# A change to a kernel

A Trainium2 kernel in raw Bass for eight cores. Each change is traced through the code before it is run; then its result is given, and at the end why.

## The inputs

From the reference program:

~~~python
D_MODEL = 1024
BATCH = 8
SEQ = 2048
DEPTH = 1
DEC_BATCH = 32
DEC_SEQ = 16
S5_GROUP = 16
S5_GROUPS = 32
S5_WIDTH = S5_GROUP * S5_GROUPS
S5_STATE = 64
LRU_WIDTH = D_MODEL
LRU_HEADS = 16
LRU_HEAD_DIM = LRU_WIDTH // LRU_HEADS
LRU_C = 8.0
CONV_W = 4
IN_COLS = 2 * S5_WIDTH + 2 * LRU_WIDTH + 2 * D_MODEL
EPS = 1e-6
DT_MIN = 1e-3
DT_MAX = 1e-1
def setup_inputs(seed: int = 0) -> dict:
    key = jax.random.key(seed)
    ks = jax.random.split(key, 32)
    f = jnp.float32
    nrm = lambda k, s, sc: sc * jax.random.normal(k, s, f)
    x_prompt = nrm(ks[0], (BATCH, SEQ, D_MODEL), 1.0)
    x_sample = nrm(ks[1], (DEC_BATCH, DEC_SEQ, D_MODEL), 1.0)
    state_s5 = nrm(ks[2], (DEPTH, DEC_BATCH, S5_GROUPS, S5_STATE, 2), 0.3)
    state_lru = nrm(ks[3], (DEPTH, DEC_BATCH, LRU_WIDTH), 0.5)
    state_conv = nrm(ks[4], (DEPTH, DEC_BATCH, CONV_W - 1, LRU_WIDTH), 1.0)
    ln_gain = 1.0 + nrm(ks[5], (DEPTH, D_MODEL), 0.05)
    w_in = nrm(ks[6], (DEPTH, D_MODEL, IN_COLS), D_MODEL ** -0.5)
    s5_lambda_re = -0.5 * jnp.exp(nrm(ks[7], (DEPTH, S5_GROUPS, S5_STATE), 0.05))
    s5_lambda_im = (math.pi * jnp.arange(S5_STATE, dtype=f)[None, None, :]
                    + nrm(ks[8], (DEPTH, S5_GROUPS, S5_STATE), 0.02))
    s5_log_dt = jax.random.uniform(ks[9], (DEPTH, S5_GROUPS), f,
                                   math.log(DT_MIN), math.log(DT_MAX))
    s5_b_re = nrm(ks[10], (DEPTH, S5_GROUPS, S5_STATE, S5_GROUP), (2.0 * S5_GROUP) ** -0.5)
    s5_b_im = nrm(ks[11], (DEPTH, S5_GROUPS, S5_STATE, S5_GROUP), (2.0 * S5_GROUP) ** -0.5)
    s5_c_re = nrm(ks[12], (DEPTH, S5_GROUPS, S5_GROUP, S5_STATE), S5_STATE ** -0.5)
    s5_c_im = nrm(ks[13], (DEPTH, S5_GROUPS, S5_GROUP, S5_STATE), S5_STATE ** -0.5)
    s5_d = nrm(ks[14], (DEPTH, S5_GROUPS, S5_GROUP), 1.0)
    w_glu = nrm(ks[15], (DEPTH, S5_WIDTH, S5_WIDTH), S5_WIDTH ** -0.5)
    b_glu = nrm(ks[16], (DEPTH, S5_WIDTH), 0.01)
    conv_w = nrm(ks[17], (DEPTH, CONV_W, LRU_WIDTH), CONV_W ** -0.5)
    conv_b = nrm(ks[18], (DEPTH, LRU_WIDTH), 0.01)
    lru_wa = nrm(ks[19], (DEPTH, LRU_HEADS, LRU_HEAD_DIM, LRU_HEAD_DIM), LRU_HEAD_DIM ** -0.5)
    lru_ba = nrm(ks[20], (DEPTH, LRU_HEADS, LRU_HEAD_DIM), 0.01)
    lru_wx = nrm(ks[21], (DEPTH, LRU_HEADS, LRU_HEAD_DIM, LRU_HEAD_DIM), LRU_HEAD_DIM ** -0.5)
    lru_bx = nrm(ks[22], (DEPTH, LRU_HEADS, LRU_HEAD_DIM), 0.01)
    a_c = jax.random.uniform(ks[23], (DEPTH, LRU_WIDTH), f, 0.9, 0.999)
    a_base = a_c ** (1.0 / LRU_C)
    lru_lambda = jnp.log(a_base) - jnp.log1p(-a_base)
    w_pa = nrm(ks[24], (DEPTH, S5_WIDTH, D_MODEL), S5_WIDTH ** -0.5)
    w_pb = nrm(ks[25], (DEPTH, LRU_WIDTH, D_MODEL), LRU_WIDTH ** -0.5)
    w_out = nrm(ks[26], (DEPTH, D_MODEL, D_MODEL), D_MODEL ** -0.5)
    final_gain = 1.0 + nrm(ks[27], (D_MODEL,), 0.05)
    return {'x_prompt': x_prompt, 'x_sample': x_sample, 'state_s5': state_s5,
            'state_lru': state_lru, 'state_conv': state_conv, 'ln_gain': ln_gain,
            'w_in': w_in, 's5_lambda_re': s5_lambda_re, 's5_lambda_im': s5_lambda_im,
            's5_log_dt': s5_log_dt, 's5_b_re': s5_b_re, 's5_b_im': s5_b_im,
            's5_c_re': s5_c_re, 's5_c_im': s5_c_im, 's5_d': s5_d, 'w_glu': w_glu,
            'b_glu': b_glu, 'conv_w': conv_w, 'conv_b': conv_b, 'lru_wa': lru_wa,
            'lru_ba': lru_ba, 'lru_wx': lru_wx, 'lru_bx': lru_bx, 'lru_lambda': lru_lambda,
            'w_pa': w_pa, 'w_pb': w_pb, 'w_out': w_out, 'final_gain': final_gain}
~~~

## The kernel

This version passes the check below. Parts that the changes do not touch are left out, as marked.

~~~python
import numpy as np
import concourse.bass as bass
import concourse.mybir as mybir
from concourse.bass_utils import run_bass_kernel_spmd
F32 = mybir.dt.float32
BF16 = mybir.dt.bfloat16
I32 = mybir.dt.int32
AF = mybir.ActivationFunctionType
ALU = mybir.AluOpType
NCORES = 8
D = 1024
NTOK = 2048 + 64
NT, HB, NU = 704, 352, 3
NC = NT // 8
NPC = 80
NBLK, NPAIR = 17, 9
RING, AHEAD = 8, 6
NXR = 12
PAD, GB = 4, 358
NG = 2 * NT + 2 * GB
NCP = NC
TWO_PI = float(2 * np.pi)
KZ, KC, K1, K8, NK = 0, 8, 8, 15, 16
FV_CW, FV_CB, FV_BA, FV_BX, FV_LAM, FV_BG, FV_LNG, NFV = 0, 32, 40, 48, 56, 64, 68, 76
class Arena:
    def __init__(self, ap, off=0):
        self.ap = ap
        self.off = off
    def take(self, shape, dt=F32):
        n = int(np.prod(shape[1:]))
        words = (n + 1) // 2 if dt == BF16 else n
        assert self.off + words <= self.ap.shape[1], (self.off, words, self.ap.shape)
        v = self.ap[:, self.off:self.off + words]
        self.off += words
        if dt != F32:
            v = v.bitcast(dt)
        if len(shape) == 3:
            v = v.rearrange("p (a b) -> p a b", b=shape[2])
        elif len(shape) == 4:
            v = v.rearrange("p (a b c) -> p a b c", b=shape[2], c=shape[3])
        return v
class Chain:
    def __init__(self, eng, sem):
        self.eng, self.sem, self.n, self.prior = eng, sem, 0, None
    def ready(self):
        if self.prior is not None:
            self.eng.wait_ge(*self.prior)
        return self.eng
    def put(self, ins, sem=None):
        if sem is None:
            self.n += 1
            ins.then_inc(self.sem, 1)
            self.prior = (self.sem, self.n)
        else:
            ins.then_inc(sem, 1)
            self.prior = (sem, 1)
def plan():
    for p in range(3):
        yield "norm", p, 0
    yield "ua", 0, 0
    yield "ua", 1, 0
    yield "norm", 3, 1
    yield "ua", 2, 0
    yield "ua", 3, 0
    yield "shin", 0, 0
    yield "za", 0, 0
    yield "za", 1, 0
    yield "norm", 4, 1
    yield "za", 2, 0
    yield "za", 3, 0
    yield "norm", 5, 1
    for i in range(4):
        yield "ua", i, 1
    yield "shin", 0, 1
    yield "norm", 6, 2
    yield "norm", 7, 2
    for q in range(4):
        yield "bct", q, 0
    yield "kv", 0, 0
    yield "z", 0, 0
    for q in range(4):
        yield "toep", q, 0
    yield "norm", 8, 2
    for i in range(4):
        yield "za", i, 1
    yield "z", 1, 0
    for i in range(4):
        yield "ua", i, 2
    yield "shin", 0, 2
    yield "y", 0, 0
    for i in range(4):
        yield "za", i, 2
    yield "z", 0, 1
    yield "y", 1, 0
    yield "shout", 0, 0
    yield from zbs(0, 6)
    yield "z", 1, 1
    yield "y", 0, 1
    yield from zbs(6, 10)
    yield "glu", 0, 0
    yield "z", 0, 2
    yield "y", 1, 1
    yield "shout", 0, 1
    yield from zbs(10, 15)
    yield "z", 1, 2
    yield "y", 0, 2
    yield from zbs(15, 20)
    yield "glu", 0, 1
    yield "y", 1, 2
    yield "shout", 0, 2
    yield from zbs(20, 24)
    for j in range(9):
        if j < 8:
            yield "ub", j, 0
        if j > 0:
            yield "gate", j - 1, 2
            yield "exp", j - 1, 0
        if j < 8:
            yield "ub", j, 1
        if j > 0:
            yield "ga", j - 1, 0
            yield "sqrt", j - 1, 0
        if j == 1:
            yield "glu", 0, 2
        if j < 8:
            yield "gate", j, 0
            yield "ub", j, 2
            yield "cast", j, 1
        if j > 0:
            yield "ga", j - 1, 1
        if j < 8:
            yield "gate", j, 1
        yield "rec", j, 0
        if j > 0:
            yield "decay", j - 1, 0
            yield "ga", j - 1, 2
    for c in range(8):
        for u in range(NU):
            if (c, u) == (7, 2):
                for b in range(4):
                    yield "out", b, 0
            yield "merge", c, u
    for b in range(4, NBLK):
        yield "out", b, 0
def zbs(a, b):
    for n in range(a, b):
        yield "zb", n // 3, n % 3
FRONT = ("norm", "ua", "za", "zb", "ub", "merge", "out")
COLS = {"ua": 0, "za": 4, "ub": 8, "zb": 16, "ga": 24, "gb": 32, "pa": 40, "pb": 48}
def tables():
    front, side, ring = {}, {}, []
    nf = ns = 0
    for stage, k, u in plan():
        if stage in FRONT:
            front[stage, k, u] = nf
            nf += 1
        names = {"merge": ["gb", "pa", "pb"]}.get(stage, [stage])
        for name in names:
            if name in COLS and (name, k) not in ring:
                ring.append((name, k))
        parts = {"bct": 1, "kv": 1, "toep": 1, "z": 2, "y": 2, "glu": 4, "gate": 2, "ga": 1, "merge": 2}.get(stage, 0)
        for q in range(parts):
            side[stage, k, u, q] = ns
            ns += 1
    return front, side, ring
def build_program():
    nc = bass.Bass("TRN2", target_bir_lowering=False)
    def din(name, shape, dt=F32):
        return nc.dram_tensor(name, list(shape), dt, kind="ExternalInput").ap()
    def dout(name, shape, dt=F32):
        return nc.dram_tensor(name, list(shape), dt, kind="ExternalOutput").ap()
    def dmid(name, shape, dt):
        return nc.dram_tensor(name, list(shape), dt, kind="Internal").ap()
    def sb(name, shape, dt=F32):
        return nc.alloc_sbuf_tensor(name, list(shape), dt).ap()
    def sem(name):
        return nc.alloc_semaphore(name)
    x_all = din("x_all", [NTOK, D])
    w_in_h = din("w_in_h", [40, 128, 1024])
    w_glu_h = din("w_glu_h", [128, 4, 512])
    w_pa_h = din("w_pa_h", [8, 128, 512])
    w_pb_h = din("w_pb_h", [8, 128, 1024])
    w_out_h = din("w_out_h", [128, 8, 1024])
    wa_h = din("wa_h", [128, 8, 128])
    wx_h = din("wx_h", [128, 8, 128])
    fvec_h = din("fvec_h", [128, NFV])
    ln_h = din("ln_h", [128, D])
    fg_h = din("fg_h", [128, D])
    s5prm_h = din("s5prm_h", [128, 3, 16])
    s5b_h = din("s5b_h", [128, 2, 16, 16])
    s5c_h = din("s5c_h", [128, 2, 16, 16])
    dmask_h = din("dmask_h", [128, 512])
    ident_h = din("ident_h", [128, 128])
    kvec_h = din("kvec_h", [128, NK])
    cvec_h = din("cvec_h", [128, NC])
    st_h_h = din("st_h_h", [128, 8, 5])
    st_halo_h = din("st_halo_h", [128, 8, 5, 3])
    st_s5_h = din("st_s5_h", [128, 2, 16, 5])
    y_all = dout("y_all", [NTOK, D])
    o_h = dout("o_h", [128, 8, 5])
    o_halo = dout("o_halo", [128, 8, 5, 3])
    o_s5 = dout("o_s5", [128, 2, 16, 5])
    d_u = [dmid(f"d_u{u}", [128, 8, 4 * NC], BF16) for u in range(NU)]
    d_y = [dmid(f"d_y{u}", [128, 8, 4 * NC], BF16) for u in range(NU)]
    hT = sb("hT", [128, 8, PAD + NTOK], BF16)
    ybz_w = sb("ybz_w", [128, 8448])
    gz_w = sb("gz_w", [128, 4224])
    ring = [sb(f"ring{i}", [128, 1024], BF16) for i in range(RING)]
    wab_w = sb("wab_w", [128, 1024])
    glu_w = sb("glu_w", [128, 1024])
    fvec = sb("fvec", [128, NFV])
    ident = sb("ident", [128, 128])
    identp = sb("identp", [128, 240], BF16)
    clam = sb("clam", [128, 8])
    hv = sb("hv", [128, 32])
    R8 = sb("R8", [128, 16])
    hst = sb("hst", [128, 8, 5])
    halo = sb("halo", [128, 8, 5, 3])
    s5st = sb("s5st", [128, 2, 16, 5])
    statA = sb("statA", [128, 4, 4])
    statB = sb("statB", [128, NXR, 4])
    small = sb("small", [128, 364])
    R = sb("R", [128, 24512])
    slot = [nc.alloc_psum_tensor(f"slot{i}", [128, 1024], F32).ap() for i in range(4)]
    szb = ybz_w.bitcast(BF16).rearrange("p (j t) -> p j t", j=8)
    sza = gz_w.bitcast(BF16).rearrange("p (j t) -> p j t", j=4)
    wa_bd = wab_w[:, 0:512].bitcast(BF16).rearrange("p (a b) -> p a b", b=128)
    wx_bd = wab_w[:, 512:1024].bitcast(BF16).rearrange("p (a b) -> p a b", b=128)
    w_glu = glu_w.bitcast(BF16).rearrange("p (a b) -> p a b", b=512)
    A = Arena(R)
    ua = [A.take([128, 8, 4, NC], BF16) for _ in range(NU)]
    U8 = [A.take([128, 8, 4, NC], BF16) for _ in range(NU)]
    U8 = [U8[2], U8[0], U8[1]]
    T_off = A.off
    ZR, ZI, WR, WI, S1, S2 = (A.take([128, 8, NC]) for _ in range(6))
    Sp = [[A.take([128, 8, NC], BF16) for _ in range(2)] for _ in range(2)]
    T_end = A.off
    CC, CS, R8T = (A.take([128, 16, NC]) for _ in range(3))
    K_off = A.off
    Toep = A.take([128, 32, 128], BF16)
    BcT = A.take([128, 16, 2, 128], BF16)
    Cc2 = A.take([128, 16, 2, 128], BF16)
    sga = [R[:, off:off + 1056].bitcast(BF16) for off in [4224 + 1056 * k for k in range(4)] + [1056 * k for k in range(4)]]
    A = Arena(R, T_off)
    xc, rb, ig = ([A.take([128, NG]) for _ in range(2)] for _ in range(3))
    a2 = A.take([128, NG])
    xcb = [A.take([128, 2 * GB], BF16) for _ in range(2)]
    A = Arena(R, T_off)
    mT = A.take([128, 8, NTOK], BF16)
    ma = [A.take([128, NT]) for _ in range(2)]
    mb = [A.take([128, NT]) for _ in range(2)]
    sgb = [A.take([128, NT], BF16) for _ in range(2)]
    xr = [A.take([128, D]) for _ in range(3)]
    fg = A.take([128, D])
    xr += [glu_w, wab_w] + [R[:, 1056 * k:1056 * k + D] for k in range(3)] + [gz_w[:, D * k:D * k + D] for k in range(4)]
    w_out = R[:, 4224:4224 + 4096].bitcast(BF16).rearrange("p (a b) -> p a b", b=1024)
    junkB = ybz_w[:, 0:512].bitcast(BF16)
    xt = [R[:, 2816 + 1024 * i:2816 + 1024 * i + 1024] for i in range(4)]
    ln = wab_w
    b2 = glu_w[:, 0:512].rearrange("p (r a b) -> p r a b", r=2, b=16)
    c2 = glu_w[:, 512:1024].rearrange("p (r a b) -> p r a b", r=2, b=16)
    A = Arena(ybz_w, 4224)
    xsb = [A.take([128, D], BF16) for _ in range(4)]
    TA, TB = (A.take([128, 8, 8, 16]) for _ in range(2))
    Kv = TA.rearrange("p a b c -> p (a b c)")[:, 0:256].bitcast(BF16)
    A = Arena(R[:, T_off:T_end])
    Gz = [A.take([128, 16, 8, 16]) for _ in range(2)]
    PWre, PWim = (A.take([128, 16, NK]) for _ in range(2))
    Bre, Bim = (A.take([128, 16, 16]) for _ in range(2))
    dmask = A.take([128, 512])
    A = Arena(R[:, K_off:])
    KA, KG, MAG = (A.take([128, 16, NK]) for _ in range(3))
    pNI = A.take([128, 16, NK], I32)
    pNF, pHS, PC, PS_, FRK = (A.take([128, 16, NK]) for _ in range(5))
    tb = A.take([128, 16, 16])
    CHT = A.take([128, 16, NC])
    cNI, FRC, cHS = CS.bitcast(I32), CC, CC
    A = Arena(small)
    prm = A.take([128, 3, 16])
    kvec = A.take([128, NK])
    cvec = A.take([128, NC])
    dt_, are, angt, nr, t1, t2, den, cre, cim, FRK8 = (A.take([128, 16]) for _ in range(10))
    yv, av, xv, zv, z2, pv = (A.take([128, 8]) for _ in range(6))
    lam_re, lam_im, logdt = prm[:, 0, :], prm[:, 1, :], prm[:, 2, :]
    ncim = sb("ncim", [128, 16, 16])
    tmpR, tmpI = small[:, 0:40].rearrange("p (a b) -> p a b", b=5), small[:, 40:80].rearrange("p (a b) -> p a b", b=5)
    front, side, wl = tables()
    place = {key: n for n, key in enumerate(wl)}
    def bc_last(ap2, n):
        return ap2.unsqueeze(2).broadcast_to([128, ap2.shape[1], n])
    def bc_mid(ap2, n):
        return ap2.unsqueeze(1).broadcast_to([128, n, ap2.shape[1]])
    def grp(ap4, two, gi):
        return ap4[two * 64:two * 64 + 64, gi, :, :].rearrange("p a b -> p (a b)")
    def rows_of(b):
        return min(128, NTOK - 128 * b), 128 * b
    def fs(key):
        return slot[front[key] % 2]
    def ss(key):
        return slot[2 + side[key] % 2]
    def halves(ps):
        return ps.rearrange("p (b x) -> p b x", b=2)[:, :, 0:HB]
    def two(ap):
        return ap.rearrange("p (b x) -> p b x", b=2)
    def unit(ap, u):
        return ap[:, NT * u:NT * u + NT]
    def wide(u):
        return HB if u < 2 else GB
    def tap_in(key, u, w):
        return fs(key).rearrange("p (b x) -> p b x", b=2)[:, :, 1 + w:1 + w + wide(u)]
    def sample_v(key):
        return fs(key)[:, 798:874].rearrange("p (s l) -> p s l", l=19)
    def part(ap, u):
        return ap[:, NT * u:NT * u + 2 * wide(u)]
    def gaps(ap):
        return ap[:, 2048:NG].rearrange("p (s l) -> p s l", l=19)
    def gated(key, u):
        return ss(key).rearrange("p (b x) -> p b x", b=2)[:, :, 0:wide(u)]
# ... lines 319 to 328 left out
    s_wd = [sem(f"wd{i}") for i in range(RING)]
    s_ua, s_za, s_zb, s_ga = (sem(n) for n in ("uad", "zad", "zbd", "gad"))
    s_du = [sem(f"du{u}") for u in range(NU)]
    s_u8 = [sem(f"u8{u}") for u in range(NU)]
# ... lines 333 to 343 left out
    for stage, k, u in plan():
# ... lines 345 to 351 left out
        elif stage == "zb":
            fdone.append((s_zb, n + 1))
        elif stage == "ub":
            fdone.append((s_cv, 3 * n + 3))
# ... lines 356 to 370 left out
        elif stage == "y":
            sdone += [(s_ge, 4 * u + 2 * k + q + 1) for q in range(2)]
        elif stage == "glu":
            sdone += [(s_yg, 4 * u + q + 1) for q in range(4)]
        elif stage == "gate":
            sdone += [(s_r, n + 1), (s_i, n + 1)]
    def sp(e):
        def xrload(b):
            n, r0 = rows_of(b)
            e.dma_start(out=xr[b % NXR][0:n, :], in_=x_all[r0:r0 + n, :]).then_inc(s_xr[b % NXR], 16)
        def xload(b):
            n, r0 = rows_of(b)
            if b >= 4:
                e.wait_ge(s_xb, b - 3)
            e.dma_start(out=xt[b % 4][0:n, :], in_=x_all[r0:r0 + n, :]).then_inc(s_xl[b % 4], 16)
# ... lines 386 to 390 left out
        for stage, k, u in plan():
            if stage == "norm":
                for b in range(2 * k + 4, NBLK if k == 5 else 2 * k + 6):
                    if k <= 5:
                        xload(b)
# ... lines 396 to 439 left out
    def pe(e):
        def bank_ab(key):
            f = front[key]
            if f >= 2:
                e.wait_ge(*fdone[f - 2])
            return fs(key)
        def bank_cd(key):
            s = side[key]
            if s >= 2:
                e.wait_ge(*sdone[s - 2])
            return ss(key)
        def chunk(name, k, u):
            n = place[name, k]
            if u == 0:
                e.wait_ge(s_wd[n % RING], 16 * (n // RING + 1))
            return ring[n % RING].rearrange("p (a b) -> p a b", b=128)
        def win(name, k, u, out):
            w = chunk(name, k, u)
            t0 = PAD + NT * u
            for h in range(2):
                for kk in range(8):
                    m = e.matmul(out[:, 512 * h:512 * h + HB], lhsT=w[:, kk, :], rhs=hT[:, kk, t0:t0 + HB], start=kk == 0, stop=kk == 7)
                t0 += HB
            return m
        e.wait_ge(s_vset, 1)
        for stage, k, u in plan():
# ... lines 466 to 481 left out
            elif stage == "ub":
# ... lines 483 to 486 left out
                for h in range(2):
                    t0 = NT * u + wide(u) * h
                    cols = PAD + (wide(u) if u < 2 or h == 0 else 640 - GB)
                    for kk in range(8):
                        m = e.matmul(out[:, 512 * h:512 * h + cols], lhsT=w[:, kk, :], rhs=hT[:, kk, t0:t0 + cols], start=kk == 0, stop=kk == 7)
# ... lines 492 to 534 left out
            elif stage == "y":
# ... lines 536 to 539 left out
                for q in range(2):
                    psv = bank_cd((stage, k, u, q)).rearrange("p (b x) -> p b x", b=2)[:, :, 0:HB].rearrange("p b (g c) -> p b g c", g=4)
                    i = 2 * k + q
                    for term in range(3):
                        for gl in range(4):
                            for w in range(2):
                                g = 8 * i + 2 * gl + w
                                gp, h = 4 * i + gl, slice(64 * w, 64 * w + 64)
                                if term == 0:
                                    m = e.matmul(psv[:, w, gl, :], lhsT=Toep[:, 16 * w + gp, :], rhs=U8[u][:, g % 8, g // 8, :], start=gl == 0, stop=False)
                                else:
                                    m = e.matmul(psv[:, w, gl, :], lhsT=Cc2[h, gp, term - 1, :], rhs=Sp[k][term - 1][h, 4 * q + gl, :], start=False, stop=term == 2 and gl == 3)
                    m.then_inc(s_s, 1)
            elif stage == "glu":
                if u == 0:
                    e.wait_ge(s_glw, 16)
# ... lines 556 to 563 left out
            elif stage == "gate":
                if n3 == 0:
                    e.wait_ge(s_wab, 32)
                if u == 1:
                    e.wait_ge(s_xcm, k + 1)
                else:
                    e.wait_ge(s_xcb, 2 * k + 1 + u // 2)
                for q, w in ((0, wa_bd), (1, wx_bd)):
# ... lines 572 to 609 left out
    def act(e):
# ... lines 611 to 628 left out
        def squares(k):
            for b in range(2 * k, min(2 * k + 2, NBLK)):
                m, _ = rows_of(b)
                st = statA[0:m, b % 4, :]
                e.wait_ge(s_xl[b % 4], 16 * (b // 4 + 1))
                if b >= 4:
                    e.wait_ge(s_f, front["norm", b // 2 - 2, (b // 2 - 2) // 3] + 1)
                    e.wait_ge(s_xb, b - 3)
                e.activation(out=xsb[b % 4][0:m, :], in_=xt[b % 4][0:m, :], func=AF.Square, accum_out=st[:, 0:1]).then_inc(s_sq, 1)
                e.wait_ge(s_sq, b + 1)
                e.activation(out=st[:, 1:2], in_=st[:, 0:1], func=AF.Sqrt, bias=1e-6, scale=1.0 / D).then_inc(s_sd, 1)
        squares(0)
        for stage, k, u in plan():
# ... lines 642 to 645 left out
            if stage == "norm":
# ... lines 647 to 664 left out
                if k < NPAIR - 1:
                    e.copy(out=hT[:, :, r0:r0 + 256].rearrange("p k (b t) -> p b k t", b=2), in_=psv).then_inc(s_hT, 1)
                else:
                    e.copy(out=hT[:, :, r0:r0 + 64], in_=psv[:, 0, :, 0:64]).then_inc(s_hT, 1)
            elif stage == "ua":
# ... lines 670 to 676 left out
            elif stage == "zb":
                if n == 12:
                    e.wait_ge(s_s, side["toep", 3, 0, 0] + 1)
                e.activation(out=two(unit(szb[:, k, :], u)), in_=halves(fs(key)), func=AF.Silu).then_inc(s_zb, 1)
            elif stage == "kv":
                e.wait_ge(s_av, 1)
# ... lines 683 to 691 left out
            elif stage == "y":
                for q in range(2):
                    e.wait_ge(s_s, side[stage, k, u, q] + 1)
                    psv = ss((stage, k, u, q)).rearrange("p (b x) -> p b x", b=2)[:, :, 0:HB].rearrange("p b (g c) -> p b g c", g=4)
                    e.activation(out=U8[u][:, :, 2 * k + q, :].rearrange("p (g w) c -> p w g c", w=2), in_=psv, func=AF.Gelu_apprx_tanh).then_inc(s_ge, 1)
            elif stage == "glu":
                for q in range(4):
                    e.wait_ge(s_s, side[stage, k, u, q] + 1)
# ... lines 700 to 742 left out
            elif stage == "ga":
# ... lines 744 to 746 left out
                if n == 12:
                    e.wait_ge(s_gtm, 3)
                    e.wait_ge(s_s, side["glu", 0, 2, 3] + 1)
                e.wait_ge(s_s, side[stage, k, u, 0] + 1)
                e.activation(out=two(unit(sga[k], u)), in_=halves(ss((stage, k, u, 0))), func=AF.Tanh, scale=0.5).then_inc(s_ga, 1)
# ... lines 752 to 758 left out
            elif stage == "out":
# ... lines 760 to 762 left out
                if k == 0:
                    e.wait_ge(s_s, side["merge", 7, 1, 1] + 1)
                else:
                    e.wait_ge(s_sqB, k)
                e.activation(out=junkB[0:m, :], in_=xr[k % NXR][0:m, :], func=AF.Square, accum_out=st[:, 0:1]).then_inc(s_sqB, 1)
                e.wait_ge(s_sqB, k + 1)
                e.activation(out=st[:, 1:2], in_=st[:, 0:1], func=AF.Sqrt, bias=1e-6, scale=1.0 / D).then_inc(s_sdB, 1)
    def dve(e):
        c = Chain(e, s_vs)
        def tt(out, a, b, op, to=None):
            c.put(c.ready().tensor_tensor(out=out, in0=a, in1=b, op=op), to)
        def ts(out, a, s1, op0, s2=None, op1=None):
            if op1 is None:
                c.put(c.ready().tensor_scalar(out=out, in0=a, scalar1=s1, scalar2=None, op0=op0))
            else:
                c.put(c.ready().tensor_scalar(out=out, in0=a, scalar1=s1, scalar2=s2, op0=op0, op1=op1))
        def cp(out, a):
            c.put(c.ready().tensor_copy(out=out, in_=a))
        def norm(b):
            n, _ = rows_of(b)
            st = statA[0:n, b % 4, :]
            if b == 0:
                e.wait_ge(s_ln, 16)
            e.wait_ge(s_sd, b + 1)
            e.reciprocal(out=st[:, 2:3], in_=st[:, 1:2]).then_inc(s_rcp, 1)
            e.wait_ge(s_rcp, b + 1)
            e.scalar_tensor_tensor(out=xsb[b % 4][0:n, :], in0=xt[b % 4][0:n, :], scalar=st[:, 2:3], in1=ln[0:n, :], op0=ALU.mult, op1=ALU.mult).then_inc(s_xb, 1)
        def family(half, k0, Xre, Xim):
            G = slice(8 * half, 8 * half + 8)
            def pw(p):
                return p[:, G, k0:k0 + 8].unsqueeze(3).broadcast_to([128, 8, 8, 16])
            def bb(x):
                return x[:, G, :].unsqueeze(2).broadcast_to([128, 8, 8, 16])
            tt(TA, pw(PWre), bb(Xre), ALU.mult)
            tt(TB, pw(PWim), bb(Xim), ALU.mult)
            yield G
            tt(TA, pw(PWre), bb(Xim), ALU.mult)
            tt(TB, pw(PWim), bb(Xre), ALU.mult)
            yield G
# ... lines 802 to 858 left out
        for half in range(2):
            norm(8 + 4 * half)
            for r, G in enumerate(family(half, KZ, Bre, Bim)):
                m = c.ready().tensor_tensor(out=flat(Gz[r][:, G]), in0=flat(TA), in1=flat(TB), op=ALU.add if r else ALU.subtract)
                if r:
                    m.then_inc(s_gz, 1)
                    c.prior = (s_gz, half + 1)
                else:
                    c.put(m)
                norm(9 + 4 * half + r)
            norm(11 + 4 * half)
        norm(16)
        lamv = fvec[:, FV_LAM:FV_LAM + 8]
        ts(yv, lamv, -1.0, ALU.mult)
        tt(av, yv, lamv, ALU.max, to=s_av)
        for half in range(2):
            for r, G in enumerate(family(half, KC, c2[:, 0, :, :], c2[:, 1, :, :])):
                o = Cc2[:, G, r, :]
                if r == 0:
                    m = c.ready().tensor_tensor(out=o, in0=flat(TA), in1=flat(TB), op=ALU.subtract)
                else:
                    m = c.ready().scalar_tensor_tensor(out=o, in0=flat(TA), scalar=-1.0, in1=flat(TB), op0=ALU.mult, op1=ALU.subtract)
                m.then_inc(s_c2, 1)
                c.prior = (s_c2, 2 * half + r + 1)
        c.ready()
        e.wait_ge(s_s, side["kv", 0, 0, 0] + 1)
        for w in range(2):
            psv = ss(("kv", 0, 0, 0)).rearrange("p (w x) -> p w x", w=2)[:, w, 0:256]
            e.tensor_tensor(out=Kv[:, 256 * w:256 * w + 256], in0=psv, in1=dmask[:, 256 * w:256 * w + 256], op=ALU.add).then_inc(s_kv, 1)
        e.wait_ge(s_xv, 1)
        ts(zv, xv, 2.0, ALU.add)
        c.put(c.ready().reciprocal(out=zv, in_=zv))
        tt(zv, zv, xv, ALU.mult)
        tt(z2, zv, zv, ALU.mult)
        ts(pv, z2, 1.0 / 11, ALU.mult, 1.0 / 9, ALU.add)
        for cst in (1.0 / 7, 1.0 / 5, 1.0 / 3, 1.0):
            tt(pv, pv, z2, ALU.mult)
            ts(pv, pv, cst, ALU.add)
        tt(pv, pv, zv, ALU.mult)
        ts(yv, yv, 0.0, ALU.max)
        c.put(c.ready().scalar_tensor_tensor(out=pv, in0=pv, scalar=2.0, in1=yv, op0=ALU.mult, op1=ALU.add))
        ts(clam, pv, -8.0, ALU.mult)
        ts(hv[:, 0:8], fvec[:, FV_BA:FV_BA + 8], 0.5, ALU.mult)
        ts(hv[:, 8:16], fvec[:, FV_BX:FV_BX + 8], 0.5, ALU.mult)
        ts(hv[:, 16:24], clam, 0.5, ALU.mult)
        ts(hv[:, 24:28], fvec[:, FV_BG:FV_BG + 4], 0.5, ALU.mult)
        c.ready()
        e.wait_ge(s_hs2, 5)
        for stage, k, u in plan():
            key = (stage, k, u)
            n = 3 * k + u
            if stage == "z" and (k, u) == (0, 0):
                for q in range(4):
                    e.wait_ge(s_s, side["bct", q, 0, 0] + 1)
            if stage == "z":
                v = 2 * u + k
                G = slice(8 * k, 8 * k + 8)
                cc, cs, r8 = CC[:, G, :], CS[:, G, :], R8T[:, G, :]
                fl = lambda ap: ap.rearrange("p a c -> p (a c)")
                if v > 0:
                    e.wait_ge(s_sp, v)
                if v == 4:
                    for tab in (CC, CS):
                        e.tensor_copy(out=tab[:, :, 80:88].rearrange("p a (s c) -> p a s c", c=2), in_=tab[:, :, 0:2].unsqueeze(2).broadcast_to([128, 16, 4, 2])).then_inc(s_vs, 1)
                    e.memset(R8T[:, :, 80:88:2], 0.0).then_inc(s_vs, 1)
                    e.wait_ge(s_vs, c.n + 3)
                nf = 1 if u < 2 else 5
                for q in range(2):
                    sl = slice(4 * q, 4 * q + 4)
                    psv = ss((stage, k, u, q)).rearrange("p (b x) -> p b x", b=2)[:, :, 0:HB].rearrange("p b (g r c) -> p b g r c", g=2, r=2)
                    four = lambda ap: ap[:, sl, :].rearrange("p (b g) c -> p b g c", b=2)
                    e.wait_ge(s_s, side[stage, k, u, q] + 1)
                    e.tensor_tensor(out=four(ZR), in0=psv[:, :, :, 0, :], in1=four(cc), op=ALU.mult)
                    e.tensor_tensor(out=four(S1), in0=psv[:, :, :, 1, :], in1=four(cs), op=ALU.mult)
                    e.tensor_tensor(out=four(ZI), in0=psv[:, :, :, 1, :], in1=four(cc), op=ALU.mult)
                    e.tensor_tensor(out=four(S2), in0=psv[:, :, :, 0, :], in1=four(cs), op=ALU.mult).then_inc(s_zd, 1)
                r8b = R8[:, G].unsqueeze(2).broadcast_to([128, 8, nf])
                e.tensor_tensor(out=tmpR[:, :, 0:nf], in0=s5st[:, 0, G, 0:nf], in1=r8b, op=ALU.mult)
                e.tensor_tensor(out=tmpI[:, :, 0:nf], in0=s5st[:, 1, G, 0:nf], in1=r8b, op=ALU.mult).then_inc(s_v, 1)
                e.wait_ge(s_zd, 2 * v + 2)
                e.tensor_tensor(out=ZR, in0=ZR, in1=S1, op=ALU.add)
                e.tensor_tensor(out=ZI, in0=ZI, in1=S2, op=ALU.subtract).then_inc(s_z1, 1)
                e.wait_ge(s_v, 5 * v + 1)
                e.wait_ge(s_z1, v + 1)
                for Z, tmp in ((ZR, tmpR), (ZI, tmpI)):
                    m = e.tensor_tensor(out=Z[:, :, 0:1], in0=Z[:, :, 0:1], in1=tmp[:, :, 0:1], op=ALU.add)
                    if u == 2:
                        m = e.tensor_tensor(out=Z[:, :, 80:88:2], in0=Z[:, :, 80:88:2], in1=tmp[:, :, 1:5], op=ALU.add)
                m.then_inc(s_v, 1)
                e.wait_ge(s_v, 5 * v + 2)
                e.tensor_tensor_scan(out=fl(WR), data0=fl(r8), data1=fl(ZR), initial=0.0, op0=ALU.mult, op1=ALU.add).then_inc(s_v, 1)
                e.tensor_tensor_scan(out=fl(WI), data0=fl(r8), data1=fl(ZI), initial=0.0, op0=ALU.mult, op1=ALU.add).then_inc(s_v, 1)
                e.wait_ge(s_v, 5 * v + 4)
                e.tensor_tensor(out=S2, in0=WI, in1=cs, op=ALU.mult)
                e.tensor_tensor(out=S1, in0=WR, in1=cc, op=ALU.mult)
                e.tensor_tensor(out=ZI, in0=WR, in1=cs, op=ALU.mult)
                e.tensor_tensor(out=ZR, in0=WI, in1=cc, op=ALU.mult).then_inc(s_v, 1)
                e.wait_ge(s_v, 5 * v + 5)
                if v > 1:
                    e.wait_ge(s_s, side["y", k, u - 1, 1] + 1)
                e.tensor_tensor(out=Sp[k][0][:, :, 1:NC], in0=S1[:, :, 0:NC - 1], in1=S2[:, :, 0:NC - 1], op=ALU.subtract).then_inc(s_vs, 1)
                e.tensor_tensor(out=Sp[k][1][:, :, 1:NC], in0=ZR[:, :, 0:NC - 1], in1=ZI[:, :, 0:NC - 1], op=ALU.add).then_inc(s_vs, 1)
                c.n += 2 if v != 4 else 5
                e.wait_ge(s_vs, c.n)
                for r in range(2):
                    m = e.tensor_copy(out=Sp[k][r][:, :, 0:1], in_=s5st[:, r, G, 0:1])
                    if u == 2:
                        m = e.tensor_copy(out=Sp[k][r][:, :, 80:88:2], in_=s5st[:, r, G, 1:5])
                m.then_inc(s_spf, 1)
                e.wait_ge(s_spf, v + 1)
                last = slice(NC - 1, NC) if u < 2 else slice(NPC - 1, NPC)
                e.tensor_tensor(out=s5st[:, 0, G, 0:1], in0=S1[:, :, last], in1=S2[:, :, last], op=ALU.subtract)
                m = e.tensor_tensor(out=s5st[:, 1, G, 0:1], in0=ZR[:, :, last], in1=ZI[:, :, last], op=ALU.add)
                if u == 2:
                    e.tensor_tensor(out=s5st[:, 0, G, 1:5], in0=S1[:, :, 81:88:2], in1=S2[:, :, 81:88:2], op=ALU.subtract)
                    m = e.tensor_tensor(out=s5st[:, 1, G, 1:5], in0=ZR[:, :, 81:88:2], in1=ZI[:, :, 81:88:2], op=ALU.add)
                m.then_inc(s_sp, 1)
            elif stage == "glu":
                e.wait_ge(s_ya[u], 128)
                e.wait_ge(s_za, 4 * u + 4)
                yz = sza[:, :, NT * u:NT * u + NT]
                e.tensor_tensor(out=yz.rearrange("p i (t c) -> p i t c", t=8), in0=ua[u].rearrange("p t i c -> p i t c"),
                                in1=yz.rearrange("p i (t c) -> p i t c", t=8), op=ALU.mult).then_inc(s_gtm, 1)
                e.wait_ge(s_gtm, u + 1)
                for q in range(4):
                    e.wait_ge(s_gsg, 4 * u + q + 1)
                    o = two(yz[:, q, :])
                    e.scalar_tensor_tensor(out=o, in0=halves(ss((stage, k, u, q))), scalar=1.0, in1=o, op0=ALU.add, op1=ALU.mult).then_inc(s_yg, 1)
            elif stage == "rec":
                new, old = k < 8, k > 0
                sn, so, j = k % 2, (k - 1) % 2, k - 1
                cw = [fvec[:, FV_CW + 4 * k + w:FV_CW + 4 * k + w + 1] for w in range(3)]
                def tap(v, w):
                    if not new:
                        return
                    if w == 0:
                        e.wait_ge(s_ub, 3 * k + v + 1)
                    else:
                        e.wait_ge(s_cv, 9 * k + 3 * v + w)
                    o = part(xc[sn], v).rearrange("p (b x) -> p b x", b=2)
                    e.scalar_tensor_tensor(out=o, in0=tap_in(("ub", k, v), v, w), scalar=cw[w], in1=o, op0=ALU.mult, op1=ALU.add).then_inc(s_cv, 1)
                def cast(v):
                    if not new:
                        return
                    m = 3 * k + v
                    if m >= 2:
                        e.wait_ge(s_s, side["gate", (m - 2) // 3, (m - 2) % 3, 1] + 1)
                    e.wait_ge(s_cv, 3 * m + 3)
                    e.tensor_copy(out=xcb[m % 2][:, 0:2 * wide(v)], in_=part(xc[sn], v)).then_inc(s_xcb, 1)
                tap(0, 0)
                tap(0, 1)
                tap(0, 2)
                tap(1, 0)
                cast(0)
                tap(1, 1)
                if old:
                    e.wait_ge(s_i, 3 * k)
                    e.scalar_tensor_tensor(out=ig[so], in0=ig[so], scalar=1.0, in1=xc[so], op0=ALU.add, op1=ALU.mult).then_inc(s_g1, 1)
                tap(1, 2)
                tap(2, 0)
                tap(2, 1)
                if old:
                    e.wait_ge(s_q, k)
                    e.wait_ge(s_g1, k)
                    e.tensor_tensor(out=ig[so], in0=ig[so], in1=a2, op=ALU.mult).then_inc(s_gg, 1)
                tap(2, 2)
                if old:
                    e.wait_ge(s_gg, k)
                    e.tensor_copy(out=gaps(ig[so])[:, :, 2], in_=hst[:, j, 1:5])
                    e.wait_ge(s_a, k)
                    e.memset(gaps(rb[so])[:, :, 2], 0.0).then_inc(s_gap, 1)
                cast(2)
                if old:
                    e.wait_ge(s_gap, k)
                    e.tensor_tensor_scan(out=rb[so], data0=rb[so], data1=ig[so], initial=hst[:, j, 0:1], op0=ALU.mult, op1=ALU.add).then_inc(s_scan, 1)
                    e.wait_ge(s_scan, k)
                    if j == 0:
                        e.wait_ge(s_zb, 24)
                    e.tensor_tensor(out=szb[:, j, 0:2048], in0=rb[so][:, 0:2048], in1=szb[:, j, 0:2048], op=ALU.mult)
                    Y = szb[:, j, 2048:NTOK].rearrange("p (s l) -> p s l", l=16)
                    e.tensor_tensor(out=Y, in0=gaps(rb[so])[:, :, 3:19], in1=Y, op=ALU.mult).then_inc(s_yb, 1)
            elif stage == "merge":
                b = n % 2
                if n == 0:
                    e.wait_ge(s_yb, 8)
                    e.wait_ge(s_hst, 8)
                e.wait_ge(s_ga, n + 1)
                e.wait_ge(s_s, side[stage, k, u, 0] + 1)
                if n >= 2:
                    e.wait_ge(s_mT, n - 1)
                for h in range(2):
                    nat = lambda ap: two(ap)[:, h, :].rearrange("p (c t) -> p c t", t=8)
                    m = e.scalar_tensor_tensor(out=nat(ma[b]), in0=nat(unit(sga[k], u)), scalar=1.0,
                                               in1=halves(ss((stage, k, u, 0)))[:, h, :].rearrange("p (t c) -> p c t", t=8), op0=ALU.add, op1=ALU.mult)
                m.then_inc(s_ma, 1)
                e.wait_ge(s_tgb, n + 1)
                e.wait_ge(s_s, side[stage, k, u, 1] + 1)
                e.scalar_tensor_tensor(out=two(mb[b]), in0=two(sgb[b]), scalar=1.0, in1=halves(ss((stage, k, u, 1))), op0=ALU.add, op1=ALU.mult).then_inc(s_mb, 1)
                e.wait_ge(s_ma, n + 1)
                e.wait_ge(s_mb, n + 1)
                e.scalar_tensor_tensor(out=unit(mT[:, k, :], u), in0=ma[b], scalar=0.5, in1=mb[b], op0=ALU.mult, op1=ALU.add).then_inc(s_mT, 1)
            elif stage == "out":
                m, _ = rows_of(k)
                st = statB[0:m, k % NXR, :]
                X = xr[k % NXR][0:m, :]
                if k == 0:
                    e.wait_ge(s_fg, 16)
                e.wait_ge(s_xr[k % NXR], 16 * (k // NXR + 1))
                e.wait_ge(s_f, front[key] + 1)
                e.scalar_tensor_tensor(out=X, in0=fs(key)[0:m, :], scalar=0.5, in1=X, op0=ALU.mult, op1=ALU.add).then_inc(s_ra, 1)
                e.wait_ge(s_sdB, k + 1)
                e.reciprocal(out=st[:, 2:3], in_=st[:, 1:2]).then_inc(s_rcB, 1)
                e.wait_ge(s_rcB, k + 1)
                e.scalar_tensor_tensor(out=X, in0=X, scalar=st[:, 2:3], in1=fg[0:m, :], op0=ALU.mult, op1=ALU.mult).then_inc(s_fin, 1)
    def pool(e):
        src = {"ua": 0, "za": 4, "ub": 8, "zb": 16, "ga": 24, "gb": 32}
        def load(n):
            name, k = wl[n]
            if n >= RING:
                was, kw = wl[n - RING]
                if was in ("pa", "pb"):
                    e.wait_ge(s_s, side["merge", kw, 2, 0 if was == "pa" else 1] + 1)
                else:
                    if was == "ga":
                        e.wait_ge(s_s, side[was, kw, 2, 0] + 1)
                    else:
                        e.wait_ge(s_f, front["merge" if was == "gb" else was, kw, 2] + 1)
            if name == "pa":
                e.dma_start(out=ring[n % RING][:, 0:512], in_=w_pa_h[k]).then_inc(s_wd[n % RING], 16)
            elif name == "pb":
                e.dma_start(out=ring[n % RING], in_=w_pb_h[k]).then_inc(s_wd[n % RING], 16)
            else:
                e.dma_start(out=ring[n % RING], in_=w_in_h[src[name] + k]).then_inc(s_wd[n % RING], 16)
        for n in range(4):
            load(n)
        e.wait_ge(s_xb, 4)
        for n in range(4, RING):
            load(n)
        for stage, k, u in plan():
            n = 3 * k + u
            if stage in COLS and u == 2:
                n8 = place[stage, k] + AHEAD
                if RING <= n8 < len(wl):
                    load(n8)
            elif stage == "merge" and u == 2:
                for name in ("gb", "pa", "pb"):
                    n8 = place[name, k] + AHEAD
                    if RING <= n8 < len(wl):
                        load(n8)
            if stage == "z" and u == 1 and k == 0:
                e.wait_ge(s_c2, 4)
                e.wait_ge(s_kv, 2)
                e.dma_start(out=w_glu, in_=w_glu_h).then_inc(s_glw, 16)
                e.wait_ge(s_xb, NBLK)
                e.dma_start(out=wa_bd, in_=wa_h).then_inc(s_wab, 16)
                e.dma_start(out=wx_bd, in_=wx_h).then_inc(s_wab, 16)
            elif stage == "rec" and k > 0:
                e.wait_ge(s_scan, k)
                e.tensor_copy(out=hst[:, k - 1, 0:1], in_=rb[(k - 1) % 2][:, 2047:2048])
                e.tensor_copy(out=hst[:, k - 1, 1:5], in_=gaps(rb[(k - 1) % 2])[:, :, 18]).then_inc(s_hst, 1)
            elif stage == "merge" and u == 2 and 3 <= k:
                if k == 3:
                    e.wait_ge(s_ma, 12)
                    for kk in range(8):
                        e.dma_start(out=w_out[:, kk, :], in_=w_out_h[:, kk, :]).then_inc(s_wo, 16)
    with nc.Block() as block:
        block.sync(sp)
        block.tensor(pe)
        block.scalar(act)
        block.vector(dve)
        block.gpsimd(pool)
    return nc
_CACHE = {}
def _host_layout(inp, core):
    f = np.float32
    g = lambda k: np.asarray(inp[k], dtype=f)
    b0 = 4 * core
    d = {}
    d["x_all"] = np.ascontiguousarray(np.concatenate([g("x_prompt")[core], g("x_sample")[b0:b0 + 4].reshape(64, D)], axis=0))
    return d
def _shared_layout(inp):
    f = np.float32
    g = lambda k: np.asarray(inp[k], dtype=f)
    d = {}
    w_in = g("w_in")[0]
    d["w_in_h"] = np.ascontiguousarray(w_in.reshape(8, 128, 40, 128).transpose(2, 1, 0, 3).reshape(40, 128, 1024))
    fm = lambda w, kc: np.ascontiguousarray(w.reshape(kc, 128, w.shape[1]).transpose(1, 0, 2))
    d["w_glu_h"] = fm(g("w_glu")[0], 4)
    fc = lambda w, kc: np.ascontiguousarray(w.reshape(kc, 128, 8, 128).transpose(2, 1, 0, 3).reshape(8, 128, kc * 128))
    d["w_pa_h"] = fc(g("w_pa")[0], 4)
    d["w_pb_h"] = fc(g("w_pb")[0], 8)
    d["w_out_h"] = fm(g("w_out")[0], 8)
    for nm, src in (("wa_h", "lru_wa"), ("wx_h", "lru_wx")):
        w = g(src)[0]
        bd = np.zeros((128, 8, 128), f)
        for h in range(16):
            two, jp = h % 2, h // 2
            bd[two * 64:two * 64 + 64, jp, two * 64:two * 64 + 64] = w[h]
        d[nm] = bd
    vecf = lambda v: np.ascontiguousarray(v.reshape(-1, 128).T)
    fv = np.zeros((128, NFV), f)
    cw = g("conv_w")[0]
    fv[:, FV_CW:FV_CW + 32] = cw.reshape(4, 8, 128).transpose(2, 1, 0).reshape(128, 32)
    fv[:, FV_CB:FV_CB + 8] = vecf(g("conv_b")[0])
    fv[:, FV_BA:FV_BA + 8] = vecf(g("lru_ba")[0].reshape(-1))
    fv[:, FV_BX:FV_BX + 8] = vecf(g("lru_bx")[0].reshape(-1))
    fv[:, FV_LAM:FV_LAM + 8] = vecf(g("lru_lambda")[0])
    fv[:, FV_BG:FV_BG + 4] = vecf(g("b_glu")[0])
    fv[:, FV_LNG:FV_LNG + 8] = vecf(g("ln_gain")[0])
    d["fvec_h"] = fv
    d["ln_h"] = np.ascontiguousarray(np.broadcast_to(g("ln_gain")[0][None, :], (128, D)))
    d["fg_h"] = np.ascontiguousarray(np.broadcast_to(g("final_gain")[None, :], (128, D)))
    def gp_layout(a):
        sh = a.shape[2:]
        a = a.reshape(16, 2, 64, *sh)
        perm = (1, 2, 0) + tuple(range(3, 3 + len(sh)))
        return np.ascontiguousarray(a.transpose(*perm).reshape(128, 16, *sh))
    lam_re, lam_im = g("s5_lambda_re")[0], g("s5_lambda_im")[0]
    logdt = np.broadcast_to(g("s5_log_dt")[0][:, None], (32, 64))
    d["s5prm_h"] = np.ascontiguousarray(np.stack([gp_layout(lam_re), gp_layout(lam_im), gp_layout(np.ascontiguousarray(logdt))], axis=1))
    d["s5b_h"] = np.ascontiguousarray(np.stack([gp_layout(g("s5_b_re")[0]), gp_layout(g("s5_b_im")[0])], axis=1))
    cT = lambda c: gp_layout(np.ascontiguousarray(c.transpose(0, 2, 1)))
    d["s5c_h"] = np.ascontiguousarray(np.stack([cT(g("s5_c_re")[0]), cT(g("s5_c_im")[0])], axis=1))
    dd = g("s5_d")[0].reshape(16, 2, 16)
    dm = np.zeros((8, 16, 2, 16, 16), f)
    for ch in range(16):
        dm[7, ch, :, :, ch] = dd[:, :, ch].T
    d["dmask_h"] = np.ascontiguousarray(dm.reshape(128, 512))
    d["ident_h"] = np.eye(128, dtype=f)
    kv = np.concatenate([np.arange(7, -1, -1), np.arange(1, 9)]).astype(f)
    d["kvec_h"] = np.ascontiguousarray(np.broadcast_to(kv[None, :], (128, NK)))
    d["cvec_h"] = np.ascontiguousarray(np.broadcast_to(np.arange(1, NCP + 1, dtype=f)[None, :], (128, NCP)))
    return d
def _state_layout(inp, core):
    f = np.float32
    b0 = 4 * core
    d = {}
    sl = np.asarray(inp["state_lru"], f)[0, b0:b0 + 4]
    sth = np.zeros((128, 8, 5), f)
    sth[:, :, 1:5] = sl.reshape(4, 8, 128).transpose(2, 1, 0)
    d["st_h_h"] = sth
    sc = np.asarray(inp["state_conv"], f)[0, b0:b0 + 4]
    stc = np.zeros((128, 8, 5, 3), f)
# ... lines 1202 to 1208 left out
def kernel(**inputs):
# ... lines 1210 to 1220 left out
    R = res.results
# ... lines 1222 to 1224 left out
    def s5_out(o, idx):
        a = o[:, :, :, idx].reshape(2, 64, 2, 16, len(idx))
        return a.transpose(4, 3, 0, 1, 2).reshape(len(idx), 32, 64, 2)
    def h_out(o, idx):
        return o[:, :, idx].transpose(2, 1, 0).reshape(len(idx), D)
    def c_out(o, idx):
        return o[:, :, idx, :].transpose(2, 3, 1, 0).reshape(len(idx), 3, D)
# ... lines 1232 to 1240 left out
~~~

## The check

Each version is built for the chip and then run in the instruction-level simulator with its race detector on. The run must end, and the outputs must be finite and agree with the reference within bounds. A version can fail by a data race, a semaphore race, a deadlock, NaN or inf, wrong values, a read of memory that it has not written, or a refusal by the build. The simulator fills memory that was never written with NaN and refuses most reads of bytes that still belong to an earlier tile.

## Change 1, to the kernel above

~~~diff
--- before.py
+++ after.py
@@ -93,22 +93,22 @@
     yield "z", 0, 1
     yield "y", 1, 0
     yield "shout", 0, 0
-    yield from zbs(0, 6)
+    yield from zbs(0, 3)
     yield "z", 1, 1
     yield "y", 0, 1
-    yield from zbs(6, 10)
+    yield from zbs(3, 6)
     yield "glu", 0, 0
     yield "z", 0, 2
     yield "y", 1, 1
     yield "shout", 0, 1
-    yield from zbs(10, 15)
+    yield from zbs(6, 8)
     yield "z", 1, 2
     yield "y", 0, 2
-    yield from zbs(15, 20)
+    yield from zbs(8, 10)
     yield "glu", 0, 1
     yield "y", 1, 2
     yield "shout", 0, 2
-    yield from zbs(20, 24)
+    yield from zbs(10, 12)
     for j in range(9):
         if j < 8:
             yield "ub", j, 0
@@ -119,9 +119,10 @@
             yield "ub", j, 1
         if j > 0:
             yield "ga", j - 1, 0
+            if j == 1:
+                yield "glu", 0, 2
             yield "sqrt", j - 1, 0
-        if j == 1:
-            yield "glu", 0, 2
+            yield from zbs(10 + 2 * j, 12 + 2 * j if j < 7 else 10 + 2 * j)
         if j < 8:
             yield "gate", j, 0
             yield "ub", j, 2
@@ -1032,8 +1033,7 @@
                     e.wait_ge(s_gap, k)
                     e.tensor_tensor_scan(out=rb[so], data0=rb[so], data1=ig[so], initial=hst[:, j, 0:1], op0=ALU.mult, op1=ALU.add).then_inc(s_scan, 1)
                     e.wait_ge(s_scan, k)
-                    if j == 0:
-                        e.wait_ge(s_zb, 24)
+                    e.wait_ge(s_zb, 3 * j + 3)
                     e.tensor_tensor(out=szb[:, j, 0:2048], in0=rb[so][:, 0:2048], in1=szb[:, j, 0:2048], op=ALU.mult)
                     Y = szb[:, j, 2048:NTOK].rearrange("p (s l) -> p s l", l=16)
                     e.tensor_tensor(out=Y, in0=gaps(rb[so])[:, :, 3:19], in1=Y, op=ALU.mult).then_inc(s_yb, 1)
~~~

### Trace

1. The diff, hunk by hunk.
 - `plan()` middle part: the `zbs` slices shrink to 0-2, 3-5, 6-7, 8-9, 10-11, touching front indices, ring places and `s_zb` timing.
 - `plan()` loop: `"glu", 0, 2` moves ahead of `"sqrt", 0, 0`, and two `zb` units are placed after each `sqrt`.
 - `dve`: the wait `e.wait_ge(s_zb, 24)` for j == 0 becomes `e.wait_ge(s_zb, 3 * j + 3)` for every j.

2. Is every `zb` unit yielded exactly once? The new `yield from` has twelve spaces, so it sits inside `if j > 0`. For j = 1 it gives range(12, 14), for j = 2 range(14, 16), for j = 6 range(22, 24). For j = 7 both ends are 24, and for j = 8 both are 26, so those are empty. With 0-11 ahead of the loop, all 24 appear once, in ascending n.

3. Does the szb wait cover the right bytes? `zb` (k, u) has n = 3k + u, and ACT does `.then_inc(s_zb, 1)` in ascending n. Head j ends at n = 3j + 2, hence count 3j + 3. In `rec` k, j = k - 1, so the wait is 3k. By `rec` 1 the plan has emitted 14 units (3 needed); by `rec` 4, 20 (12 needed); by `rec` 8, 24 (24 needed). ACT is strict FIFO and is the only printed incrementer of `s_zb`. The multiply in place on `szb[:, j, ...]` thus follows the Silu writes of that head.

4. Ring places, from `tables()`: ua 0-3, za 4-7, zb0 to zb3 at 8-11, ub0 12, ub1 13, ga0 14, zb4 15, ub2 16, ga1 17, zb5 18, ub3 19, ga2 20, ub4 21, ga3 22, zb6 23, ub5 24, ga4 25, zb7 26, ub6 27, ga5 28, ub7 29, ga6 30, ga7 31, then gb0 32. From place 32 on the order is what it was.

5. Could a load be skipped, repeated or late? Each u == 2 triggers place + 6.
 - Start: ua2 and ua3 trigger 8 and 9; the za stages trigger 10-13; zb0 to zb3 trigger 14-17; ub0 triggers 18.
 - j = 1: ub1 triggers 19, ga0 triggers 20. j = 2: zb4 (its u2 is n = 14) triggers 21, ub2 22, ga1 23.
 - j = 3: zb5 24, ub3 25, ga2 26. j = 4: ub4 27, ga3 28. j = 5: zb6 29, ub5 30, ga4 31. j = 6: zb7 32, ub6 33, ga5 34. j = 7 and 8: 35, 36, 37.
 The u2 events occur in place order, so every load is issued once and ascending. Load 26 (zb7) is issued in j = 3 and first read in j = 5; load 21 (ub4) in j = 2 and read in j = 4.

6. Can a load overwrite weights still wanted? zb4 at place 15 (slot 7) lives from j = 1 to j = 2. Its successor is load 23, which waits `front["zb", 4, 2] + 1` on `s_f`. Load 23 is issued after ga1 u2, later in the plan than zb4 u2. Likewise load 26 waits zb5 u2, load 31 waits zb6 u2 and load 34 waits zb7 u2, all emitted before. Load 22 waits on ga0 u2 through `s_s`, at the end of j = 1. `s_wd[n % RING]` counts stay 16 * (n // 8 + 1), and PE has waited on each earlier count before the `s_f` or `s_s` that releases the next load. No two loads of one slot overlap, so no wait there can be met by the wrong DMA.

7. Front banks. In a middle iteration the order is ub j 0, ub j 1, zb, zb, ub j 2, ub j+1 0, on two alternating slots. The first zb therefore waits `fdone` of ub j 0, `(s_cv, 3 * n + 3)`, and the second that of ub j 1. The taps run on DVE in order, each waiting the previous `s_cv`, so 9j + 3 and 9j + 6 mean tap(0,2) and tap(1,2) have finished reading PSUM. ub j 2 waits the first zb's `s_zb`; ub j+1 0 waits the second's. All users take `fs(key)` from the new table, so a shifted parity follows. The Trainium skill's PSUM page states that two engines in one bank at once raise a collision; these edges keep them apart.

8. Does the added wait close a cycle? PE now holds the second zb of iteration j until tap(1,2) of `rec` j. On DVE, before that tap, stand `cast(0)`, which waits for gate (j-1, 1), and the `ig` operation, which waits `s_i` ≥ 3j. That is gate (j-1, 2), which PE and ACT issue earlier in iteration j. tap(1,0) needs ub j 1 from ACT, also ahead of the zb pair. tap(2,0), `s_q` and `s_a` come after tap(1,2) on DVE, so the zb pair needs none of them. Then gate j 0 and ub j 2 proceed.

9. Could `rec` j - 1 be stuck behind a zb of iteration j? It waits `s_zb` ≥ 3(j - 1); iterations up to j - 1 already emit 10 + 2j. At j = 6 that is 15 against 22; at j = 7 it is 18, with all 24 emitted. The last rec needs 24, all emitted by j = 6. No cycle.

10. The moved `glu`. `sqrt` and `zb` have no entry in `parts`, so `side` numbering stays ga 0 0, glu 0 2 (four), gate 1 0. DVE takes glu between `rec` 0 and `rec` 1 in both orders. PE's third glu part waits DVE's `s_yg` from the first, which waits `s_gsg` from ACT. ACT now reaches glu before sqrt 0, and the printed DVE glu has no wait on `s_q`. zb 12 follows glu on PE and waits a tap of `rec` 1, after glu on DVE too. Consistent order on all three queues.

11. Overlays. szb head 4 starts at word 4 * 1056 = 4224, where `xsb`, `TA` and `Kv` lived. `if n == 12` still guards the first such write with the toep wait, and it now runs later. `junkB` belongs to `out`, after the merges that follow every zb. Shapes and operands are unchanged.

12. Left out: PE's zb branch and most of its ub branch, the ACT bodies of ub, sqrt and glu, and most of `sp`. A count there tied to the old zb position cannot be seen. The riskiest new access is PE writing a zb into a bank whose ub taps are still pending; it is closed by `e.wait_ge(*fdone[f - 2])` with `fdone.append((s_cv, 3 * n + 3))`. No fault was found in the printed lines, so the forecast is a pass, with the unseen branches as the remaining doubt.

Verdict before the run: it passes the check (chance of passing: 86 in 100).

### Result

The version passed the check. It also gave the right result on a Trainium2 chip.

## Why change 1 passed

A near version deadlocked:

~~~text
DeadlockException: Deadlock detected!
simulate(): machine quiescent with 5 timeline(s) still parked — deadlock:
  Core 0: DVE waits for ACT, ACT waits for PE, PE waits for DVE.
  Core 0: DVE is stuck at I-5758 (EventSemaphore, just before kernel.py:987): gsgd (Sem167) is 8 and must be >= 9. ACT I-4735 (Activation, kernel.py:702) would add 1, but comes 6 instructions after I-4729, where ACT is stuck; 3 more instructions would add to it.
  Core 0: ACT is stuck at I-4729 (EventSemaphore, just before kernel.py:681): f (Sem135) is 50 and must be >= 51. PE I-1883 (Matmult, kernel.py:462) would add 1, but comes 17 instructions after I-1866, where PE is stuck; 71 more instructions would add to it.
[cut]
~~~

From that version to this one:

~~~diff
--- before.py
+++ after.py
@@ -120,8 +120,8 @@
         if j > 0:
             yield "ga", j - 1, 0
+            if j == 1:
+                yield "glu", 0, 2
             yield "sqrt", j - 1, 0
             yield from zbs(10 + 2 * j, 12 + 2 * j if j < 7 else 10 + 2 * j)
-        if j == 1:
-            yield "glu", 0, 2
         if j < 8:
             yield "gate", j, 0
~~~

The fragile place is iteration j = 1, where `zb` 12 and the last `glu` meet.

By the printed order, nine norm, twelve ua, twelve za, twelve zb and five ub units (0,0 to 1,1) precede `zb` (4, 0), so its front index is 50. `bank_ab` makes it wait `fdone[48]`, the entry of `ub` (1, 0): `s_cv` >= 12. That count comes from `tap(0, 2)` of `rec` 1, and DVE takes `rec` 1 only after `"glu", 0, 2`.

In the near version `glu` stood after `yield from zbs(...)`. DVE waited in `glu` for gsgd >= 9 (4·2 + 0 + 1). The ACT instruction that adds it comes 6 after I-4729, where ACT waited for f >= 51, the count of `zb` 12. PE would give that count at I-1883, 17 after I-1866. The printed part says PE waits for DVE without naming the semaphore; by the code it is likely `s_cv` >= 12.

Placing `yield "glu", 0, 2` before `sqrt` and `zbs` puts `glu` ahead of `zb` 12 on PE and ACT; on DVE, which has no `zb` branch, `glu` already stood ahead of `rec` 1. The cycle is gone.

The deciding rule comes from the code: every engine walks `plan()` in order, so whatever PE and ACT must do before DVE can reach the tap that frees a unit's bank must stand before that unit in the plan. The tap itself may stand later, as `rec` 1 does after `zb` 12, because it runs on DVE.

The trace in hindsight. The forecast was right. Step 10 decided it: "`zb` 12 follows `glu` on PE and waits a tap of `rec` 1, after `glu` on DVE too".

Step 1, "after each `sqrt`": only for j = 1 to 6, as step 2 then finds. Step 7, "each waiting the previous `s_cv`": taps with w = 0 wait `s_ub`; only w = 1 and 2 wait `s_cv`. Step 11, "after the merges": `out` 0 to 3 stand before `merge` (7, 2) in the plan.

The ring places, load triggers and `s_zb` counts recount correctly. The PE `zb` branch is left out, as step 12 says. The pass settles that doubt for the simulator, and the chip run also gave the right result.

To carry over. When units are slipped into a shared per-engine plan, find which instruction frees each unit's PSUM bank and check that whatever the other queues must do for it, and for the work ahead of it on its own queue, stands in the plan before the unit that was slipped in.
